# A change to a kernel

A Trainium2 kernel in raw Bass. Each change is traced through the code before it is run; then its result is given, and at the end why.

## The inputs

From the reference program:

~~~python
D_MODEL = 1024
BATCH = 1
SEQ = 256
DEPTH = 2
HEAD_DIM = 64
H_SB = 4
H_FOX = 4
H_MLA = 4
H_DIL = 4
N_HEADS_OUT = H_SB + H_FOX + H_MLA + H_DIL
D_MIX = N_HEADS_OUT * HEAD_DIM
Q_BLOCK = 128
ROPE_THETA = 10000.0
MLA_Q_LORA = 256
MLA_KV_LORA = 128
MLA_NOPE = 64
MLA_ROPE = 32
MLA_V = HEAD_DIM
DIL_BRANCHES = ((128, 1), (512, 4), (2048, 16))
N_BR = len(DIL_BRANCHES)
N_SB = 3 * H_SB * HEAD_DIM
N_FOX = 3 * H_FOX * HEAD_DIM + H_FOX
N_MLA = MLA_Q_LORA + MLA_KV_LORA + MLA_ROPE
N_DIL = 3 * N_BR * H_DIL * HEAD_DIM
N_IN = N_SB + N_FOX + N_MLA + N_DIL
N_GROUPS = 4
EXPERTS_PER_GROUP = 4
N_EXPERTS = N_GROUPS * EXPERTS_PER_GROUP
TOP_K = 2
D_EXPERT = 512
MOE_BLOCK = 256
LN_EPS = 1e-5
RMS_EPS = 1e-6
D_FF = ((8 * D_MODEL // 3 + 127) // 128) * 128
FFN_HALF = 0.5
N_SUB = 3
ML_HEADS = 4
ML_QK = D_MODEL // 2
ML_V = D_MODEL
ML_DK = ML_QK // ML_HEADS
ML_DV = ML_V // ML_HEADS
ML_CHUNK = 64
ML_IN = 2 * ML_QK + 2 * ML_V + 2 * ML_HEADS
MB_EXPAND = 2
MB_GROUPS = 4
def setup_inputs(seed=0):
    out = dict(first_inputs(seed))
    for name, value in second_inputs(seed + 1).items():
        if name != "x":
            out[name + "_2"] = value
    return out
def setup_inputs(seed=0):
    import zlib
    import numpy as np
    out = dict(_drawn_inputs(seed))
    spreads = {}
    factors = {'b_forget': 3.361,
     'g_cq': 7.152,
     'g_ckv': 5.346,
     'g_head': 4.293,
     'b_group': 8.0,
     'b_expert': 8.0,
     'mb_conv_b_2': 8.0,
     'mb_D_2': 3.714}
    for name, (base, spread) in spreads.items():
        noise = np.random.default_rng([zlib.crc32(name.encode()), seed]).standard_normal(out[name].shape)
        drawn = base * np.exp(spread * noise) if base else spread * noise
        out[name] = __import__('jax').numpy.asarray(drawn.astype(out[name].dtype))
    for name, factor in factors.items():
        out[name] = (out[name] * factor).astype(out[name].dtype)
    return out
~~~

## The kernel

This version passes the check below. Parts that the changes do not touch are left out, as marked.

~~~python
from contextlib import ExitStack, contextmanager
import numpy as np
import concourse.bass as bass
from concourse import mybir
F32 = mybir.dt.float32
F32R = mybir.dt.float32r
ALU = mybir.AluOpType
ACT = mybir.ActivationFunctionType
AX = mybir.AxisListType.X
P = 128
RAW = 3
SPLIT = 2
PIECE = 2048
# ... lines 14 to 18 left out
    def at(self, more=0, times=1, per=1):
        value = times * ((self.count + more) // per)
        for i, n in self.around:
            value = i * (n * times // per) + value
        return value
    def add(self, n=1):
        self.count += n
# ... lines 26 to 29 left out
        self.raw, self.piece, self.proj = Tally(), Tally(), Tally()
        self.tr_act, self.tr_dve, self.turn, self.row = Tally(), Tally(), Tally(), Tally()
        self.y, self.mlp, self.head = Tally(), Tally(), Tally()
        self.group, self.gathered, self.block = Tally(), Tally(), Tally()
        self.even, self.odd, self.fixed, self.chunk = Tally(), Tally(), Tally(), Tally()
        self.ada, self.over, self.root, self.stick = Tally(), Tally(), Tally(), Tally()
        self.pe_step, self.act_step, self.dve_step = Tally(), Tally(), Tally()
# ... lines 37 to 40 left out
        self.ahead = 0
    def counts(self):
        return tuple(x.count for x in self.all)
    def add(self, **more):
        for name, n in more.items():
            self.all[TALLIES.index(name)].add(n)
    @contextmanager
    def loop(self, engine, n, per):
        before = self.counts()
# ... lines 50 to 102 left out
def build(nc, A, out):
    S, D = A["x"].shape[1:]
    L = A["w_in"].shape[0]
    NT = S // P
    KD = D // P
    E, FE = A["w1"].shape[1], A["w1"].shape[3]
    DFF = A["ffn_w1_2"].shape[3]
    HD = 64
    ALPHA = (2.0 * L) ** 0.25
    N_IN = A["w_in"].shape[2]
    FOX, MLA, DIL = 768, 1540, 1956
    DQ, DKV, DR = 256, 128, 32
    ML_HEADS, ML_DK, ML_DV = 4, 128, 256
# ... lines 116 to 119 left out
    with ctx:
        def sb(name, shape):
            return ctx.enter_context(nc.sbuf_tensor(name, shape, F32))
        def sem(name):
            return ctx.enter_context(nc.semaphore(name))
        def at(name, shape, dtype, where):
            return nc.alloc_sbuf_tensor_at(name, shape, dtype, offset=where)
# ... lines 127 to 135 left out
        X = sb("X", [P, NT, D])
        Y = sb("Y", [P, NT, D])
        proj_all, proj_at = region("proj", NT * N_IN)
        feat_all, feat_at = region("feat", 28 * S)
        wide, wide_at = region("wide", 4096)
        heads_all, heads_at = region("heads", 6 * 384)
        temp = sb("temp", [P, 3072])
        kv_all, kv_at = region("kv", NT * 512)
        kv = kv_all[:, :].rearrange("p (t n) -> p t n", t=NT)
        proj = proj_all[:, :].rearrange("p (t n) -> p t n", t=NT)
        feat = feat_all[:, :].rearrange("p (b s) -> p b s", s=S)
        heads = heads_all[:, :].rearrange("p (b n) -> p b n", n=384)
# ... lines 148 to 155 stand in the diff
        latent_l = at("latent_l", [P, 3, S], F32R, heads_at + 4 * 2 * 384)
        mlp_silu = proj_all[:, 0:1024].rearrange("p (t n) -> p t n", t=NT)
        mlp_h = proj_all[:, 1024:2048].rearrange("p (t n) -> p t n", t=NT)
        hTh = at("hTh", [P, 4, S], F32R, proj_at + 4 * 2048)
        hTl = at("hTl", [P, 4, S], F32R, proj_at + 4 * 3072)
        rTh = at("rTh", [P, 2, S], F32R, proj_at + 4 * 4096)
# ... lines 162 to 185 left out
        ident = sb("ident", [P, P])
# ... lines 187 to 202 left out
        g_head = sb("g_head", [P, L, KD])
# ... lines 204 to 210 left out
        c_feat = sb("c_feat", [P, KD])
        stats = sb("stats", [P, NT, 2, 6])
        mv = sb("mv", [P, NT, 2])
# ... lines 214 to 220 stand in the diff
        nmax = sb("nmax", [P, 24, NT])
        den = sb("den", [P, 24, NT])
        rden = sb("rden", [P, 24, NT])
        ps = ctx.enter_context(nc.psum_tensor("ps", [P, 8, 512], F32))
        w_router = temp[:, 0:L * KD * 20].rearrange("p (l k n) -> p l k n", l=L, k=KD)
        heads_out = wide[:, 0:2048].rearrange("p (t h d) -> p t h d", t=NT, h=16)
        dil_out = wide[:, 2048:3584].rearrange("p (b t h d) -> p b t h d", b=3, t=NT, h=4)
# ... lines 228 to 232 left out
        raw_ready = [sem(f"raw_ready{i}") for i in range(RAW)]
        raw_used = sem("raw_used")
        hi_ready = sem("hi_ready")
        piece_done = sem("piece_done")
        turned = sem("turned")
        turned_hi = sem("turned_hi")
        turned_lo = sem("turned_lo")
        proj_act = sem("proj_moved_by_act")
        proj_dve = sem("proj_moved_by_dve")
# ... lines 242 to 255 left out
        act_did = sem("act_did")
        dve_did = sem("dve_did")
# ... lines 258 to 264 left out
        output_used = sem("output_used")
        ada_added = sem("ada_added")
# ... lines 267 to 341 left out
        mean_ready = sem("mean_ready")
        root_ready = sem("root_ready")
# ... lines 344 to 368 left out
        TAKEN = [(0, 0), (0, 1)]
        for f in range(E - 1):
            TAKEN += [(f + 1, 0), (f + 1, 1), (f, 2)]
        TAKEN += [(E - 1, 2)]
        GROUPS = (0, 2, 1)
        mod_raw = nc.dram_tensor("mod_raw", (L, 9 * D), F32, kind="Internal").ap()
# ... lines 375 to 381 stand in the diff
            blocks, n = source.shape[1:]
            sp.wait_ge(raw_used, t.raw.at(1))
            sp.dma_start(ring[:, slot, 0:blocks * n].rearrange("p (k n) -> p k n", n=n),
                         source).then_inc(raw_ready[slot], 16)
            t.add(raw=1)
        def blocks_of(w):
            return w.rearrange("(k p) n -> p k n", p=P)
        def raw_arrived(eng, t, ahead):
            i = t.raw.count + ahead
            eng.wait_ge(raw_ready[i % RAW], t.raw.at(RAW + ahead, 16, RAW))
        def split_scalar(act, t, n=PIECE, raw_ahead=0):
            raw_arrived(act, t, t.ahead + raw_ahead)
            act.wait_ge(piece_done, t.piece.at(1 + t.ahead))
            i = (t.piece.count + t.ahead) % SPLIT
            j = (t.raw.count + t.ahead + raw_ahead) % RAW
            nc.scalar.copy(w_hi[:, i, 0:n], ring[:, j, 0:n]).then_inc(hi_ready, 1)
            t.ahead += 1
        def split_vector(dve, t, n=PIECE, raw_ahead=0):
            dve.wait_ge(hi_ready, t.piece.at(1 + t.ahead))
            i = (t.piece.count + t.ahead) % SPLIT
            j = (t.raw.count + t.ahead + raw_ahead) % RAW
            nc.vector.tensor_tensor(w_lo[:, i, 0:n], ring[:, j, 0:n], w_hi[:, i, 0:n].bitcast(F32),
                                    ALU.subtract).then_inc(raw_used, 1)
            t.ahead += 1
# ... lines 406 to 408 left out
        def split_arrived(pe, t, raw_ahead=0):
            pe.wait_ge(raw_used, t.raw.at(RAW + 1 + raw_ahead))
        def parts(t, n):
            i = t.piece.count % SPLIT
            b = PIECE // n
            return tuple(w[:, i, 0:b * n].rearrange("p (k n) -> p k n", n=n) for w in (w_hi, w_lo))
        def product(out, stat, moving, start, stop):
            (sh, sl), (mh, ml) = stat, moving
            nc.tensor.matmul(out, sh, mh, start=start, stop=False)
            nc.tensor.matmul(out, sh, ml, start=False, stop=False)
            return nc.tensor.matmul(out, sl, mh, start=False, stop=stop)
        def products_ready(eng, t, more=1):
            eng.wait_ge(piece_done, t.piece.at(more + SPLIT))
        KH = KD // 2
        x_lhs = lambda b, tt: (XTh[:, b, tt * P:(tt + 1) * P], XTl[:, b, tt * P:(tt + 1) * P])
        def project_sync(sp, t, w, c0, widths):
            for n in widths:
                for k0 in range(0, w.shape[0], KH * P):
                    load_piece(sp, t, blocks_of(w[k0:k0 + KH * P, c0:c0 + n]))
                c0 += n
                t.add(proj=1)
        def project_tensor(pe, t, lhs, widths, depth=2, arrived=None, behind=None, narrow=None, single={}, between=None):
            first = t.piece.count
            for j, n in enumerate(widths):
                pe.wait_ge(proj_act, t.proj.at(1 if j == 0 else 0))
                pe.wait_ge(proj_dve, t.proj.at(1 if j == 0 else 0))
                for k in range(0 if j in single else depth):
                    split_arrived(pe, t)
                    wh, wl = parts(t, n)
# ... lines 438 to 460 left out
        def project_first(eng, t, split, widths):
            for _ in range(2):
                split(eng, t, KH * widths[0])
        def project_move(eng, t, split, tt, widths, take, depth=2, behind=None, more=0,
# ... lines 465 to 492 left out
        def to_proj(eng, tt, c0, widths):
            starts = [c0 + sum(widths[:j]) for j in range(len(widths))]
            def take(j, src):
                dst = proj[:, tt, starts[j]:starts[j] + widths[j]]
                if tt == 0:
                    return nc.scalar.copy(dst, src)
                return nc.vector.tensor_copy(dst, src)
# ... lines 500 to 544 left out
        def pairs(src, dst, blocks, scale=None):
# ... lines 546 to 553 left out
        def turn_groups(src, high, low, blocks, scale=None):
            reads, moves = [], []
            for b in range(0, blocks, 2):
                got = [x for x in (b, b + 1) if x < blocks]
                reads.append([((x - b) * S + tt * P, src(x, tt)) for x in got for tt in range(NT)])
                if scale is None:
                    n = len(got)
                    join = lambda a: a[:, b:b + n, :].rearrange("p b s -> p (b s)")
                    moves.append([(join(high), join(low), 0, n * S, None)])
                else:
                    moves.append([(high[:, x, :], low[:, x, :], (x - b) * S, (x - b + 1) * S, scale(x))
                                  for x in got])
            return reads, moves
        def x_groups(buf):
            return turn_groups(lambda b, tt: buf[:, tt, b * P:(b + 1) * P], XTh, XTl, KD)
        def turn_tensor(pe, t, groups):
            for g, blocks in enumerate(groups):
                pe.wait_ge(turned_lo, t.turn.at(1))
                for c, src in blocks:
                    last = nc.tensor.transpose(ps[:, 4 + g % 2, c:c + P], src, ident[:, :])
                last.then_inc(turned, 1)
                t.add(turn=1)
            pe.wait_ge(turned_lo, t.turn.at(2))
        def turn_scalar(act, t, groups):
            for g, moves in enumerate(groups):
                act.wait_ge(turned, t.turn.at(1))
                for high, low, c0, c1, scale in moves:
                    src = ps[:, 4 + g % 2, c0:c1]
                    if scale is None:
                        last = nc.scalar.copy(high, src)
                    else:
                        last = nc.scalar.activation(high, src, ACT.Copy, scale=scale)
                last.then_inc(turned_hi, 1)
                t.add(turn=1)
        def turn_vector(dve, t, groups):
            for g, moves in enumerate(groups):
                dve.wait_ge(turned_hi, t.turn.at(1))
                for high, low, c0, c1, scale in moves:
                    src = ps[:, 4 + g % 2, c0:c1]
                    if scale is None:
                        last = nc.vector.tensor_tensor(low, src, high.bitcast(F32), ALU.subtract)
                    else:
                        last = nc.vector.scalar_tensor_tensor(low, src, scale, high.bitcast(F32), ALU.mult,
                                                              ALU.subtract)
                last.then_inc(turned_lo, 1)
                t.add(turn=1)
# ... lines 600 to 610 left out
        def rsqrt_scalar(act, t, n):
            act.wait_ge(dve_did, t.dve_step.at())
            nc.scalar.activation(rs[:, 1, 0:n], rs[:, 0, 0:n], ACT.Ln)
# ... lines 614 to 622 stand in the diff
            t.add(root=1)
        def softplus_vector(dve, t, n):
            u, e, l, s, m, o = (small[:, i, 0:n] for i in (0, 1, 2, 3, 4, 5))
            nc.vector.scalar_tensor_tensor(s, u, -1.0, u, ALU.mult, ALU.max).then_inc(dve_did, 1)
            t.add(dve_step=1, act_step=1)
            dve.wait_ge(act_did, t.act_step.at())
# ... lines 629 to 642 left out
        def softplus_scalar(act, t, n):
# ... lines 644 to 646 left out
            nc.scalar.activation(small[:, 2, 0:n], small[:, 1, 0:n], ACT.Ln, bias=1.0).then_inc(act_did, 1)
            t.add(dve_step=1, act_step=1)
        def layer_norm_vector(dve, t):
# ... lines 650 to 657 left out
            nc.vector.tensor_scalar(rs[:, 0, 0:NT], mv[:, :, 1], 1e-5, None, ALU.add).then_inc(mean_ready, 1)
# ... lines 659 to 686 left out
        def mlp_up_tensor(pe, t, n, arrived=None):
            for m in range(2):
                k = n // 256
                for i in range(k):
                    split_arrived(pe, t)
                    wh, wl = parts(t, n)
# ... lines 693 to 713 left out
        def mlp_down_tensor(pe, t, n, high, low, halves=(0, 1)):
            if halves[0] == 0:
                pe.wait_ge(hT_ready, t.mlp.at(1))
            for h in halves:
                split_arrived(pe, t)
                wh, wl = parts(t, 512)
# ... lines 720 to 727 left out
                last.then_inc(piece_done, 1)
                t.add(y=1, raw=1, piece=1)
        def silu_scalar(act, t, n):
            act.wait_ge(piece_done, t.piece.at(n // 256 + SPLIT))
# ... lines 732 to 739 left out
        def h_vector(dve, t, n):
            dve.wait_ge(silu_done, t.mlp.at(1))
            dve.wait_ge(piece_done, t.piece.at(2 * (n // 256) + SPLIT))
            nc.vector.tensor_tensor(mlp_h[:, :, 0:n], mlp_silu[:, :, 0:n], ps[:, 2:4, 0:n],
                                    ALU.mult).then_inc(h_ready, 1)
        def mlp_turn_vector(dve, t, n, high, low):
            dve.wait_ge(hT_hi, t.mlp.at())
            w = n // P
            nc.vector.tensor_tensor(low[:, 0:w, :].rearrange("p b s -> p (b s)"),
                                    ps[:, 4:4 + w // 2, :].rearrange("p b n -> p (b n)"),
                                    high[:, 0:w, :].rearrange("p b s -> p (b s)").bitcast(F32),
                                    ALU.subtract).then_inc(hT_ready, 1)
        def y_vector(dve, t, h, weight, piece, behind_first=None):
            for tt in range(NT):
                if tt == 0:
                    dve.wait_ge(y_ready, t.y.at(1))
                else:
                    dve.wait_ge(piece_done, t.piece.at(piece + SPLIT))
# ... lines 758 to 762 left out
            t.add(y=1)
        ADA_PIECES = 36
        def ada_row(j, m):
# ... lines 766 to 771 stand in the diff
            for i in range(first, last):
                g, k = i // KD, i % KD
                if g < 4:
                    load_piece(sp, t, by_row[:, k, g % 2, 4 * (g // 2):4 * (g // 2) + 4, :])
                else:
                    load_piece(sp, t, w[:, 2 * k:2 * k + 2, 8 * D:9 * D])
        def ada_tensor(pe, t, first, last):
            for i in range(first, last):
                g, k = i // KD, i % KD
                if k == 0:
                    pe.wait_ge(ada_added, t.ada.at(1))
# ... lines 783 to 794 left out
                done_.then_inc(raw_used, 1)
                t.add(raw=1)
                if k == KD - 1 or i == ADA_PIECES - 1:
                    t.add(ada=1)
        def ada_vector(dve, t, l, g):
# ... lines 800 to 807 stand in the diff
                last = nc.vector.tensor_tensor(to, to, ps[where, 7, :], ALU.add)
            last.then_inc(ada_added, 1)
            t.add(ada=1)
        def stage_sync(sp, t, w1, w3, w2, n):
            up_sync(sp, t, w1, n)
            up_sync(sp, t, w3, n)
# ... lines 814 to 918 left out
        def expert_sync(sp, t, l):
# ... lines 920 to 922 left out
            for u in range(3 * E):
# ... lines 924 to 927 left out
                elif u > 3:
                    f, part = TAKEN[u - 4]
# ... lines 930 to 949 left out
        def mod_pool(pool, o, c):
            l, s = c // 3, c % 3
            here = slice(16 * c, 16 * (c + 1))
            if o == 1:
                if c == 0:
                    pool.wait_ge(ada_added, 1 + 5 * L)
# ... lines 956 to 984 left out
            elif o == 5:
                pool.dma_start(mod_rows[c].rearrange("r (c n) -> c r n", n=64), mod_sum[here]).then_inc(mod_stored, 16)
        def over_pool(pool, l):
# ... lines 988 to 993 stand in the diff
                last = nc.gpsimd.tensor_tensor(Xl[:, tt, :, :], X[:, tt, :].rearrange("p (f j) -> p j f", j=KD),
                                               Xh[:, tt, :, :].bitcast(F32), ALU.subtract)
            last.then_inc(xl_ready, 1)
# ... lines 997 to 1023 left out
        def expert_tensor(pe, t):
# ... lines 1025 to 1055 left out
            def turn(f):
# ... lines 1057 to 1077 left out
            def over_up(o, c):
# ... lines 1079 to 1082 left out
                for j in range(4 * a, 4 * a + 4):
                    for hf in range(2):
                        at_ = (j % 4) * 512 + hf * 256
# ... lines 1086 to 1251 left out
        def attention_sync(sp, t, l):
            w, of_latents = A["w_in"][l], {UQ: A["w_uq"][l], UKV: A["w_ukv"][l]}
            unit = 0
            for j, n in enumerate(W_IN):
                if j in of_latents:
                    pieces = [of_latents[j]]
                else:
                    pieces = [w[k * KH * P:(k + 1) * KH * P, W_AT[j]:W_AT[j] + n] for k in range(2)]
                for piece in pieces:
                    if unit - 2 in ADA_UNITS:
                        i = ADA_UNITS.index(unit - 2)
                        ada_sync(sp, t, l, i, i + 1)
# ... lines 1264 to 1276 stand in the diff
                return proj[:, tt, c:c + P]
            reads, _ = pairs(lambda b, tt: src(first + b, tt), lambda b: feat[:, first + b, :], last - first)
            moves = [[(feat[:, b:b + 2, :].rearrange("p b s -> p (b s)"), P, 0, 2 * S, None)]
# ... lines 1280 to 1293 left out
        def take_in(tt):
            move = nc.scalar.copy if tt == 0 else nc.vector.tensor_copy
            def take(j, src):
                if j in (UQ, UKV):
                    return move((q_mla if j == UQ else kv)[:, tt, :], src)
                return move(proj[:, tt, W_AT[j]:W_AT[j] + W_IN[j]], src)
            return take
        def attention_prepare_tensor(pe, t):
# ... lines 1302 to 1311 left out
            def stick_scores(h):
                pe.wait_ge(stick_read, t.stick.at(h - 1 if h >= 2 else 0))
                if h == 0:
                    transposed(pe, t)
                    pe.wait_ge(ada_added, t.ada.at(1))
# ... lines 1317 to 1330 left out
            def behind(j):
                if j == 2:
                    pe.wait_ge(proj_act, t.proj.at())
                    pe.wait_ge(proj_dve, t.proj.at())
# ... lines 1335 to 1378 left out
        def attention_prepare_scalar(act, t, l):
            def behind(j):
# ... lines 1381 to 1414 left out
        def rotate(dve, x1, x2, cos, sin, shape, at=(temp[:, 768:1536], temp[:, 1536:2304])):
# ... lines 1416 to 1432 left out
        def attention_prepare_vector(dve, t, l):
# ... lines 1434 to 1486 left out
            def behind(j):
# ... lines 1488 to 1516 left out
                elif j == 9:
                    transposed_move_vector(dve, t, input_blocks(4, 8)[1])
                    transposed_move_vector(dve, t, mla_blocks()[1])
                    dve.wait_ge(act_did, t.act_step.at(1))
# ... lines 1521 to 1537 left out
        def stick_tensor(pe, t):
            pe.wait_ge(act_did, t.act_step.at(4))
# ... lines 1540 to 1550 left out
        def head_list():
# ... lines 1552 to 1556 left out
            for h in range(4):
                out.append(dict(q=20 + h, k=24 + h, base=0, n=96, scale=96 ** -0.5, mask=0, forget=None,
                                v=lambda tt, h=h: kv[:, tt, h * P + 64:(h + 1) * P],
                                out=heads_out[:, :, 8 + h, :]))
            for n in range(12):
                out.append(dict(q=8 + n // 2, k=14 + n // 2, base=(n % 2) * HD, n=HD, scale=HD ** -0.5,
                                mask=1 + n // 4, forget=None,
                                v=lambda tt, n=n: proj[:, tt, DIL + 1536 + n * HD:DIL + 1536 + (n + 1) * HD],
                                out=dil_out[:, n // 4, :, n % 4, :]))
# ... lines 1566 to 1577 stand in the diff
                if p >= 2:
                    pe.wait_ge(logits_ready, t.head.at(2 * p - 2))
                last = {}
# ... lines 1581 to 1597 left out
            def turn(i):
                pe.wait_ge(probs_ready, t.head.at(i + 1))
                if i >= 2:
                    pe.wait_ge(probsT_ready, t.head.at(i - 1))
# ... lines 1602 to 1605 left out
            def output(i):
                pe.wait_ge(probsT_ready, t.head.at(i + 1))
                if i >= 1:
                    pe.wait_ge(output_used, t.head.at(i))
# ... lines 1610 to 1612 left out
            turn(0)
            for i in range(NH):
                if i % 2 == 0 and i + 4 < NH:
# ... lines 1616 to 1627 stand in the diff
                    act.wait_ge(probs_turned, t.head.at(i - 1))
                for tt, (c0, c1) in enumerate(((0, P), (P, 384))):
                    last = nc.scalar.activation(probs(i)[:, c0:c1], logits(i)[:, c0:c1], ACT.Exp,
                                                bias=nmax[:, i, tt:tt + 1], accum_out=den[:, i, tt:tt + 1])
                last.then_inc(probs_ready, 1)
            def move(i):
                act.wait_ge(probs_turned, t.head.at(i + 1))
                if i >= 2:
                    act.wait_ge(output_ready, t.head.at(i - 1))
                nc.scalar.copy(probsT(i), ps[:, 2 + i % 2, 0:384]).then_inc(probsT_ready, 1)
            exponentials(0)
# ... lines 1639 to 1645 stand in the diff
                dve.wait_ge(scores_ready, t.head.at(i + 1))
                if i >= 2:
                    dve.wait_ge(probs_ready, t.head.at(i - 1))
                nc.vector.scalar_tensor_tensor(logits(i), ps[:, scores_bank(i), 0:384], HEADS[i]["scale"],
# ... lines 1650 to 1655 left out
            def use(i):
                dve.wait_ge(output_ready, t.head.at(i + 1))
                nc.vector.reciprocal(rden[:, i, :], den[:, i, :])
                dve.drain()
# ... lines 1660 to 1665 stand in the diff
                if i + 2 < NH:
# ... lines 1667 to 1766 stand in the diff
            pe.wait_ge(params_ready, t.block.at(N_BLOCKS, per=N_BLOCKS))
            for b in range(KD):
                last = product(ps[0:20, 0, 0:S], (wr_h[:, 0, b, :], wr_l[:, 0, b, :]), (XTh[:, b, :], XTl[:, b, :]),
                               start=(b == 0), stop=(b == KD - 1))
# ... lines 1771 to 1785 left out
        def route_scalar(act, t):
            turn_scalar(act, t, x_groups(X)[1])
            nc.scalar.copy(Xh[:, :, :, :], X[:, :, :].rearrange("p t (f j) -> p t j f", j=KD)).then_inc(xh_ready, 1)
            g = small[:, 1, 0:8]
            act.wait_ge(dve_did, t.dve_step.at(2))
            nc.scalar.activation(g, g, ACT.Exp).then_inc(act_did, 1)
            d = small[:, 2, 0:2]
            act.wait_ge(dve_did, t.dve_step.at(4))
            nc.scalar.activation(d, d, ACT.Exp).then_inc(act_did, 1)
            t.add(pe_step=3, act_step=2, dve_step=4)
        def route_vector(dve, t, l):
# ... lines 1797 to 1826 left out
            TT(gexp, glog, wide_(first, 4), ALU.subtract).then_inc(dve_did, 1)
            dve.wait_ge(act_did, t.act_step.at(1))
# ... lines 1829 to 1875 left out
            total = src
# ... lines 1877 to 1898 left out
        def over_vector(dve, t, l):
            TT, TS = nc.vector.tensor_tensor, nc.vector.tensor_scalar
            before, ranked = route[:, 176:192], rank[:, 0:16]
            total = route[:, 160:176]
# ... lines 1903 to 1933 left out
        def first_layer_tensor(pe, t, l):
# ... lines 1935 to 1937 left out
            layer_norm_tensor(pe, t, l, LN1G)
            route_tensor(pe, t, l)
            expert_tensor(pe, t)
# ... lines 1941 to 1947 stand in the diff
            expert_scalar(act, t)
            layer_norm_scalar(act, t)
        def first_layer_vector(dve, t, l):
# ... lines 1951 to 1964 left out
        def norm_pool(pool, k, at):
# ... lines 1966 to 1968 left out
            nc.gpsimd.tensor_tensor(rs[:, 2, at:at + 1], rs[:, 0, at:at + 1], half[:, 0:1],
                                    ALU.pow).then_inc(norm_ready, 1)
# ... lines 1971 to 1996 left out
        def before_tensor(pe, t, n):
            projected(pe, t)
            for g in range(4):
# ... lines 2000 to 2004 left out
                last.then_inc(turned, 1)
                t.add(turn=1)
        TURNED_ORDER = (0, 2, 1, 3)
        def x_arrived(pe, t, k, tt):
            pe.wait_ge(turned_lo, t.turn.at(2 - 3 + 2 * k + tt))
# ... lines 2010 to 2070 left out
        def ffn_sync(sp, t, l, f):
            w1, w3, w2 = A["ffn_w1_2"][l, f], A["ffn_w3_2"][l, f], A["ffn_w2_2"][l, f]
# ... lines 2073 to 2103 left out
        def mlstm_tensor(pe, t):
            def turn(src, bank):
# ... lines 2106 to 2180 left out
            def o_unit(i):
# ... lines 2182 to 2185 left out
                wh, wl = parts(t, 512)
# ... lines 2187 to 2194 left out
            def out_part(i, hh):
# ... lines 2196 to 2198 left out
                wh, wl = parts(t, 512)
# ... lines 2200 to 2221 left out
            def behind(j):
# ... lines 2223 to 2271 left out
        def mlstm_scalar(act, t):
            def take(j, src):
                if j == ML_G:
                    nc.scalar.copy(gateT, ps[0:8, 2, 0:S]).then_inc(gates_moved, 1)
                    return nc.scalar.copy(small[0:1, 7, 63:64], ones[0:1, 0:1])
                return ml_take(0)(j, src)
            def behind(j):
# ... lines 2279 to 2282 left out
                elif j == 3:
                    act.wait_ge(ml_turned, 2)
                    nc.scalar.activation(kT[:, 0:2, :].rearrange("p b s -> p (b s)"), ps[:, 4, :], ACT.Copy,
                                         scale=ML_DK ** -0.5).then_inc(ml_turned_out, 1)
# ... lines 2287 to 2306 left out
            def high(h):
                for b in (2 * h, 2 * h + 1):
                    act.wait_ge(ml_gated, h + 1)
                    nc.scalar.activation(OTh[:, b, :], ml_y[:, b, :], ACT.Copy,
                                         scale=ml_norm[:, b:b + 1]).then_inc(ml_high, 1)
# ... lines 2312 to 2351 left out
        def mlstm_vector(dve, t):
# ... lines 2353 to 2379 left out
            def behind(j):
# ... lines 2381 to 2391 left out
            def take(j, src):
                if j == ML_G:
                    return nc.vector.tensor_copy(small[0:1, 7, 62:63], ones[0:1, 0:1])
                return ml_take(1)(j, src)
# ... lines 2396 to 2552 left out
        def mamba_tensor(pe, t):
            m_lhs = lambda b, tt: (MTh[:, b, tt * P:(tt + 1) * P], MTl[:, b, tt * P:(tt + 1) * P])
            def turn(u):
# ... lines 2556 to 2603 left out
            def half_unit(i, tt):
                if tt == 0:
                    split_arrived(pe, t)
                wh, wl = parts(t, 512)
# ... lines 2608 to 2631 left out
            def unit(i):
                half_unit(i, 0)
                half_unit(i, 1)
            def behind(j):
# ... lines 2636 to 2721 left out
        def mamba_take(eng, tt):
            move = nc.scalar.copy if tt == 0 else nc.vector.tensor_copy
            def take(j, src):
                if j == DT:
                    return move(tok32(dt_tok)[:, tt, :], src)
                u = chunk_of.index(j)
                if u >= 2:
                    eng.wait_ge(conv_turned, u - 1)
                return move(staged[:, u % 2, tt, :], src)
# ... lines 2731 to 2749 left out
        def mamba_scalar(act, t):
# ... lines 2751 to 2756 left out
            def first_tap(u):
# ... lines 2758 to 2760 left out
                for m in range(4 * u, 4 * u + 4):
                    b = conv_block(m)
                    nc.scalar.activation(conv_acc[:, m % 8, :], turned_block(u, m % 4), ACT.Copy,
                                         scale=conv_w[:, 3, b:b + 1]).then_inc(conv_first, 1)
# ... lines 2765 to 3150 left out
def kernel(**inputs):
# ... lines 3152 to 3156 left out
    A = {name: nc.dram_tensor(f"in_{name}", a.shape, F32, kind="ExternalInput").ap()
# ... lines 3158 to 3162 left out
~~~

## The check

Each version is built for the chip and then run in the instruction-level simulator with its race detector on. The run must end, and the outputs must be finite and agree with the reference within bounds. A version can fail by a data race, a semaphore race, a deadlock, NaN or inf, wrong values, a read of memory that it has not written, or a refusal by the build. The simulator fills memory that was never written with NaN and refuses most reads of bytes that still belong to an earlier tile. The race detector takes semaphore waits and drains, with what follows from them, as order. Queue order serves between TensorE's matmuls and transposes, except in the row-tile case below; on another engine it does not order a compute instruction's write after an earlier compute instruction's read, whatever the distance. It also counts as data races, when nothing orders them, two engines on one PSUM bank and 32-partition quadrant, reads included; two matmuls from different row tiles of one tiling mode into one bank and quadrant; and two Pool instructions in which different Q7 cores both read or both write the same 16 partitions, the cores being counted from each operand's start partition. A wait on an engine's compute instruction covers its earlier compute instructions. Most reads of SBUF or PSUM bytes last written under another tensor's name are refused, padding included.

## Change 1, to the kernel above

~~~diff
--- before.py
+++ after.py
@@ -148,8 +148,8 @@
         K4 = 4 * KD * S
         XTh = at("XTh", [P, KD, S], F32R, wide_at)
         XTl = at("XTl", [P, KD, S], F32R, wide_at + K4)
-        OTh = at("OTh", [P, KD, S], F32R, feat_at)
-        OTl = at("OTl", [P, KD, S], F32R, feat_at + K4)
+        OT = [[at(f"OT{n}{part}", [P, blocks, S], F32R, proj_at + 4 * (N_IN * part + c)) for part in range(2)]
+              for n, blocks, c in (("a", 6, DIL), ("b", 2, 0))]
         MTh = at("MTh", [P, 2 * KD, S], F32R, feat_at)
         MTl = at("MTl", [P, 2 * KD, S], F32R, proj_at)
         latent_h = at("latent_h", [P, 3, S], F32R, heads_at + 4 * 4 * 384)
@@ -214,7 +214,7 @@
         rs = sb("rs", [P, 3, 32])
         row_base = sb("row_base", [P, L, 4])
         part_weight = sb("part_weight", [96, 1])
-        half = sb("half", [P, 8])
+        half = sb("half", [P, 24])
         y_row = ctx.enter_context(nc.sbuf_tensor("y_row", [P, 2, NT], mybir.dt.int32))
         small = sb("small", [P, 12, 64])
         lse = sb("lse", [P, 5, 8])
@@ -375,7 +375,7 @@
         mod_rows = nc.dram_tensor("mod_rows", (3 * L, 3, D), F32, kind="Internal").ap()
         ybuf = nc.dram_tensor("ybuf", (N_BLOCKS * 64, D), F32, kind="Internal").ap()
         MOE = (3, 12, 23, 8, 8, 16, 42, 5, 7)
-        LAYER = (60, 24, 13, 7, 7, 14, 4, 0, 0, 5, 10, 22, 20) + MOE + (3, 8)
+        LAYER = (60, 24, 13, 7, 7, 14, 4, 0, 0, 5, 9, 21, 20) + MOE + (5, 8)
         SYNC_LAYER = (60, 24, 13, 0, 0, 0, 0, 0, 0, 0, 0, 0, 0) + MOE + (0, 0)
         def load_piece(sp, t, source):
             slot = t.raw.count % RAW
@@ -614,9 +614,10 @@
             act.drain()
             nc.scalar.activation(rs[:, 2, 0:n], rs[:, 1, 0:n], ACT.Exp, scale=-0.5).then_inc(act_did, 1)
             t.add(act_step=1)
-        def root_pool(pool, n):
+        def root_pool(pool, n, at=0):
             pool.wait_ge(mean_ready, roots[0] + 1)
-            nc.gpsimd.tensor_tensor(rs[:, 2, 0:n], rs[:, 0, 0:n], half[:, 0:n], ALU.pow).then_inc(root_ready, 1)
+            nc.gpsimd.tensor_tensor(rs[:, 2, at:at + n], rs[:, 0, at:at + n], half[:, 0:n],
+                                    ALU.pow).then_inc(root_ready, 1)
             roots[0] += 1
         def root_arrived(dve, t):
             dve.wait_ge(root_ready, t.root.at(1))
@@ -766,6 +767,8 @@
             return 32 * j + m + (19 if j == 0 else 0)
         ADA_UNITS, ADA_IN_HEADS = range(4, 12), 28
         ADA_FIRST = len(ADA_UNITS)
+        RING = (list(range(8, 25)) + [(0, 0), 25, (1, 0), 26, 27, 28, (0, 1), 29, 30, 31, (1, 1), 32, 33, 34, 35])
+        OUT_UNITS = [x for x in RING if isinstance(x, tuple)]
         def ada_sync(sp, t, l, first, last):
             w = A["ada_w_2"][l].rearrange("(p k) n -> p k n", k=KD)
             by_row = w.rearrange("p k (i h n) -> p k h i n", h=2, n=512)
@@ -800,8 +803,7 @@
             if g == 0:
                 dve.wait_ge(raw_used, t.raw.at(RAW + 1))
             else:
-                behind = 0 if KD * (g + 1) <= ADA_IN_HEADS else 2
-                dve.wait_ge(raw_used, t.raw.at(RAW + min(KD * (g + 1), ADA_PIECES) - ADA_FIRST + behind))
+                dve.wait_ge(raw_used, t.raw.at(RAW + RING.index(min(KD * (g + 1), ADA_PIECES) - 1) + 1))
             parts_ = [(slice(0, P), g % 2)] if g < 4 else [(slice(32, 64), 0), (slice(64, 96), 1)]
             for where, h in parts_:
                 to = rows[where, l, h * 512:(h + 1) * 512]
@@ -988,6 +990,8 @@
             up = [A[n].rearrange("l e (r j) n -> (l e r) (j n)", j=4) for n in ("w1", "w3")]
             down = A["w2"].rearrange("l e (r q) n -> (l e r) (q n)", q=2)
             root_pool(pool, 4)
+            root_pool(pool, 24)
+            root_pool(pool, 8, 24)
             root_pool(pool, NT)
             pool.wait_ge(xh_ready, l + 1)
             for tt in range(NT):
@@ -1264,13 +1268,14 @@
                     load_piece(sp, t, blocks_of(piece))
                     unit += 1
                 t.add(proj=1)
-            ada_sync(sp, t, l, ADA_FIRST, ADA_IN_HEADS)
             w = A["w_out"][l]
-            for k in range(2):
-                load_piece(sp, t, blocks_of(w[k * KH * P:(k + 1) * KH * P, 0:512]))
-            t.add(proj=1)
-            ada_sync(sp, t, l, ADA_IN_HEADS, ADA_PIECES)
-            project_sync(sp, t, w, 512, [512])
+            for x in RING:
+                if x in OUT_UNITS:
+                    j, k = x
+                    load_piece(sp, t, blocks_of(w[k * KH * P:(k + 1) * KH * P, j * 512:(j + 1) * 512]))
+                else:
+                    ada_sync(sp, t, l, x, x + 1)
+            t.add(proj=2)
         def input_blocks(first, last):
             def src(b, tt):
                 c = b * P if b < 4 else FOX + (b - 4) * P if b < 8 else DIL + (b - 8) * P
@@ -1566,12 +1571,65 @@
             return out
         HEADS = head_list()
         NH = len(HEADS)
+        lse3 = lse[:, 0:3, :].rearrange("p b (h t) -> p b h t", t=NT)
+        DIL0 = NH - 12
         logits = lambda i: heads[:, i % 2, :]
         probs = lambda i: heads[:, 2 + i % 2, :]
         probsT = lambda i: heads[:, 4 + i % 2, :]
         scores_bank = lambda i: (0, 1, 4, 5)[i % 4]
         output_in = ps[:, 6, 0:2 * HD]
-        ADA_AT_HEAD = range(ADA_FIRST, ADA_IN_HEADS + 1)
+        TURN_AT, SQUARE_AT, SPLIT_AT = (17, 18, 19), 8, (16, 17)
+        OUT_BANK = (0, 1, 4, 5)
+        early, late = heads_out[:, :, 0:12, :], heads_out[:, :, 12:16, :]
+        early_sq = temp[:, 0:1536].rearrange("p (t n) -> p t n", t=NT)
+        late_sq = temp[:, 0:512].rearrange("p (t n) -> p t n", t=NT)
+        def ada_in_ring(pe, t, i):
+            n = RING.index(i)
+            t.add(raw=n)
+            pe.wait_ge(raw_used, t.raw.at(RAW))
+            ada_tensor(pe, t, i, i + 1)
+            t.add(raw=-n - 1)
+        def out_split_scalar(act, t, unit):
+            split_scalar(act, t, raw_ahead=RING.index(OUT_UNITS[unit]) - t.ahead)
+        def out_split_vector(dve, t, unit):
+            n = RING.index(OUT_UNITS[unit])
+            dve.wait_ge(raw_used, t.raw.at(RAW + n))
+            split_vector(dve, t, raw_ahead=n - t.ahead)
+        def turned_out(part, b):
+            return OT[0][part][:, b, :] if b < 6 else OT[1][part][:, b - 6, :]
+        def turn_out_tensor(pe, t, g):
+            for i in range(2):
+                for tt in range(NT):
+                    c = tt * D + (2 * g + i) * P
+                    last = nc.tensor.transpose(ps[:, OUT_BANK[g], i * S + tt * P:i * S + (tt + 1) * P],
+                                               wide[:, c:c + P], ident[:, :])
+            last.then_inc(turned, 1)
+            t.add(turn=1)
+        def turn_out_scalar(act, t, g, l):
+            act.wait_ge(turned, t.turn.at(1))
+            for i in range(2):
+                last = nc.scalar.activation(turned_out(0, 2 * g + i), ps[:, OUT_BANK[g], i * S:(i + 1) * S], ACT.Copy,
+                                            scale=g_head[:, l, 2 * g + i:2 * g + i + 1])
+            last.then_inc(turned_hi, 1)
+            t.add(turn=1)
+        def turn_out_vector(dve, t, g, l):
+            dve.wait_ge(turned_hi, t.turn.at(1))
+            for i in range(2):
+                last = nc.vector.scalar_tensor_tensor(turned_out(1, 2 * g + i), ps[:, OUT_BANK[g], i * S:(i + 1) * S],
+                                                      g_head[:, l, 2 * g + i:2 * g + i + 1],
+                                                      turned_out(0, 2 * g + i).bitcast(F32), ALU.mult, ALU.subtract)
+            last.then_inc(turned_lo, 1)
+            t.add(turn=1)
+        def head_means_vector(dve, sq, c, n):
+            nc.vector.tensor_reduce(small[:, 7, c:c + n], sq.rearrange("p t (h d) -> p t h d", d=HD), AX, ALU.add)
+            dve.drain()
+            nc.vector.tensor_scalar(rs[:, 0, c:c + n], small[:, 7, c:c + n], 1.0 / HD, 1e-6, ALU.mult,
+                                    ALU.add).then_inc(mean_ready, 1)
+        def head_roots_vector(dve, t, of, c, n):
+            root_arrived(dve, t)
+            root = rs[:, 2, c:c + n].rearrange("p (t h) -> p t h", t=NT).unsqueeze(3)
+            nc.vector.tensor_tensor(of, of, root.to_broadcast([P, NT, n // NT, HD]), ALU.mult)
+            dve.drain().then_inc(dve_did, 1)
         def softmax_heads_tensor(pe, t):
             def scores(p):
                 both = (2 * p, 2 * p + 1)
@@ -1616,12 +1674,15 @@
                     scores(i // 2 + 2)
                 if i + 1 < NH:
                     turn(i + 1)
-                ada_tensor(pe, t, ADA_AT_HEAD[i], ADA_AT_HEAD[i + 1])
+                ada_in_ring(pe, t, ADA_FIRST + i)
                 if i == 0:
                     stick_tensor(pe, t)
                 output(i)
+                if i in TURN_AT:
+                    pe.wait_ge(dve_did, t.dve_step.at(1))
+                    turn_out_tensor(pe, t, TURN_AT.index(i))
             t.add(head=NH)
-        def softmax_heads_scalar(act, t):
+        def softmax_heads_scalar(act, t, l):
             def exponentials(i):
                 act.wait_ge(logits_ready, t.head.at(i + 1))
                 if i >= 2:
@@ -1639,7 +1700,18 @@
             for i in range(NH):
                 if i + 1 < NH:
                     exponentials(i + 1)
+                if i == NH - 2:
+                    act.wait_ge(dve_did, t.dve_step.at(2))
+                    nc.scalar.activation(lse[:, 0:3, :], lse[:, 0:3, :], ACT.Exp).then_inc(act_did, 1)
                 move(i)
+                if i == SQUARE_AT:
+                    act.wait_ge(output_used, t.head.at(8))
+                    nc.scalar.activation(early_sq, early.rearrange("p t h d -> p t (h d)"),
+                                         ACT.Square).then_inc(act_did, 1)
+                if i in SPLIT_AT:
+                    out_split_scalar(act, t, SPLIT_AT.index(i))
+                if i in TURN_AT:
+                    turn_out_scalar(act, t, TURN_AT.index(i), l)
             t.add(head=NH)
         def softmax_heads_vector(dve, t, l):
             def mask(i):
@@ -1660,6 +1732,42 @@
                 nc.vector.tensor_tensor(HEADS[i]["out"], output_in.rearrange("p (t d) -> p t d", t=NT),
                                         rden[:, i, :].unsqueeze(2).to_broadcast([P, NT, HD]),
                                         ALU.mult).then_inc(output_used, 1)
+            TT = nc.vector.tensor_tensor
+            least, total = lse[:, 3, :], lse[:, 4, :]
+            nm = [nmax[:, DIL0 + 4 * b:DIL0 + 4 * b + 4, :].rearrange("p h t -> p (h t)") for b in range(3)]
+            weights = lambda b: lse3[:, b, :, :].rearrange("p h t -> p t h").unsqueeze(3).to_broadcast([P, NT, 4, HD])
+            def mix_exponents():
+                dve.drain()
+                TT(least, nm[0], nm[1], ALU.min)
+                dve.drain()
+                TT(least, least, nm[2], ALU.min)
+                dve.drain()
+                for b in range(3):
+                    last = TT(lse[:, b, :], least, nm[b], ALU.subtract)
+                last.then_inc(dve_did, 1)
+            def mix_others():
+                dve.wait_ge(act_did, t.act_step.at(2))
+                TT(lse[:, 0:3, :].rearrange("p b n -> p (b n)"), lse[:, 0:3, :].rearrange("p b n -> p (b n)"),
+                   den[:, DIL0:NH, :].rearrange("p h t -> p (h t)"), ALU.mult)
+                dve.drain()
+                TT(total, lse[:, 0, :], lse[:, 1, :], ALU.add)
+                dve.drain()
+                TT(total, total, lse[:, 2, :], ALU.add)
+                dve.drain()
+                nc.vector.reciprocal(total, total)
+                dve.drain()
+                TT(lse[:, 0:3, :], lse[:, 0:3, :], total.unsqueeze(1).to_broadcast([P, 3, 8]), ALU.mult)
+                dve.drain()
+                for b in range(2):
+                    TT(dil_out[:, b], dil_out[:, b], weights(b), ALU.mult)
+                dve.drain()
+                TT(dil_out[:, 0], dil_out[:, 0], dil_out[:, 1], ALU.add)
+            def mix_last():
+                dve.drain()
+                TT(dil_out[:, 2], dil_out[:, 2], weights(2), ALU.mult)
+                dve.drain()
+                TT(late, dil_out[:, 0], dil_out[:, 2], ALU.add)
+                dve.drain().then_inc(dve_did, 1)
             mask(0)
             mask(1)
             for i in range(NH):
@@ -1667,100 +1775,84 @@
                     mask(i + 2)
                 if i == 0:
                     stick_vector(dve, t)
+                if i == NH - 1:
+                    mix_others()
                 use(i)
-                if ADA_AT_HEAD[i + 1] in (16, 24):
-                    ada_vector(dve, t, l, ADA_AT_HEAD[i + 1] // KD - 1)
+                if (ADA_FIRST + i + 1) % KD == 0:
+                    ada_vector(dve, t, l, (ADA_FIRST + i + 1) // KD - 1)
+                if i == SQUARE_AT + 1:
+                    dve.wait_ge(act_did, t.act_step.at(1))
+                    head_means_vector(dve, early_sq, 0, 24)
+                if i == SQUARE_AT + 2:
+                    head_roots_vector(dve, t, early, 0, 24)
+                if i in SPLIT_AT:
+                    out_split_vector(dve, t, SPLIT_AT.index(i))
+                if i == NH - 3:
+                    mix_exponents()
+                if i == NH - 1:
+                    mix_last()
+                if i in TURN_AT:
+                    turn_out_vector(dve, t, TURN_AT.index(i), l)
             t.add(head=NH)
-        OUT = [512, 512]
-        lse3 = lse[:, 0:3, :].rearrange("p b (h t) -> p b h t", t=NT)
-        DIL0 = NH - 12
-        def head_blocks(l):
-            src = lambda b, tt: wide[:, tt * D + b * P:tt * D + (b + 1) * P]
-            return turn_groups(src, OTh, OTl, KD, lambda b: g_head[:, l, b:b + 1])
-        o_lhs = lambda b, tt: (OTh[:, b, tt * P:(tt + 1) * P], OTl[:, b, tt * P:(tt + 1) * P])
         def attention_finish_tensor(pe, t, l):
-            pe.wait_ge(raw_used, t.raw.at(RAW + 2))
-            t.add(raw=2)
-            ada_tensor(pe, t, ADA_IN_HEADS, ADA_PIECES)
-            t.add(raw=-2)
-            pe.wait_ge(dve_did, t.dve_step.at(5))
-            turn_tensor(pe, t, head_blocks(0)[0])
-            project_tensor(pe, t, o_lhs, OUT)
-            t.add(act_step=4, dve_step=5)
+            def unit(n):
+                j, k = OUT_UNITS[n]
+                pe.wait_ge(raw_used, t.raw.at(RAW + RING.index(OUT_UNITS[n]) + 1))
+                wh, wl = parts(t, 512)
+                for tt in range(NT):
+                    s = slice(tt * P, (tt + 1) * P)
+                    for b in range(KH):
+                        at_ = k * KH + b
+                        last = product(ps[:, 2 * j + tt, :], (turned_out(0, at_)[:, s], turned_out(1, at_)[:, s]),
+                                       (wh[:, b, :], wl[:, b, :]), start=(k == 0 and b == 0),
+                                       stop=(k == 1 and b == KH - 1))
+                last.then_inc(piece_done, 1)
+                t.add(piece=1)
+            pe.wait_ge(turned_lo, t.turn.at(1))
+            unit(0)
+            ada_in_ring(pe, t, 28)
+            pe.wait_ge(dve_did, t.dve_step.at(4))
+            turn_out_tensor(pe, t, 3)
+            unit(1)
+            for i in (29, 30, 31):
+                ada_in_ring(pe, t, i)
+            pe.wait_ge(turned_lo, t.turn.at(2))
+            unit(2)
+            for i in range(32, ADA_PIECES):
+                ada_in_ring(pe, t, i)
+            unit(3)
+            t.add(raw=len(RING), proj=2, act_step=3, dve_step=4, root=2)
         def attention_finish_scalar(act, t, l):
-            t.add(raw=ADA_IN_HEADS - ADA_FIRST)
-            project_first(act, t, split_scalar, OUT)
-            t.add(raw=ADA_PIECES - ADA_IN_HEADS, ada=5)
-            act.drain()
-            nc.scalar.activation(lse[:, 0:3, :].rearrange("p b n -> p (b n)"),
-                                 den[:, DIL0:NH, :].rearrange("p h t -> p (h t)"), ACT.Ln).then_inc(act_did, 1)
-            act.wait_ge(dve_did, t.dve_step.at(1))
-            nc.scalar.activation(lse[:, 0:3, :], lse[:, 0:3, :], ACT.Exp).then_inc(act_did, 1)
             act.wait_ge(dve_did, t.dve_step.at(3))
-            nc.scalar.activation(temp[:, 0:2048], wide[:, 0:2048], ACT.Square).then_inc(act_did, 1)
-            t.add(act_step=3, dve_step=4)
-            rsqrt_scalar(act, t, 32)
-            t.add(dve_step=1)
-            turn_scalar(act, t, head_blocks(l)[1])
-            def take(j, src):
-                return nc.scalar.copy(Y[:, 0, j * 512:(j + 1) * 512], src)
-            project_move(act, t, split_scalar, 0, OUT, take)
+            nc.scalar.activation(late_sq, late.rearrange("p t h d -> p t (h d)"), ACT.Square).then_inc(act_did, 1)
+            turn_out_scalar(act, t, 3, l)
+            out_split_scalar(act, t, 2)
+            out_split_scalar(act, t, 3)
+            for j in range(2):
+                act.wait_ge(piece_done, t.piece.at(3 + j + SPLIT))
+                nc.scalar.copy(Y[:, 0, j * 512:(j + 1) * 512], ps[:, 2 * j, :]).then_inc(proj_act, 1)
+            t.ahead = 0
+            t.add(raw=len(RING), piece=4, proj=2, act_step=3, dve_step=4, ada=5, root=2)
         def attention_finish_vector(dve, t, l):
-            m, total = lse[:, 3, :], lse[:, 4, :]
-            t.add(raw=ADA_IN_HEADS - ADA_FIRST)
-            dve.wait_ge(raw_used, t.raw.at(RAW))
-            project_first(dve, t, split_vector, OUT)
-            t.add(raw=ADA_FIRST - ADA_IN_HEADS)
-            dve.wait_ge(act_did, t.act_step.at(1))
-            nm = nmax[:, DIL0:NH, :].rearrange("p (b h) t -> p b (h t)", b=3)
-            nc.vector.tensor_tensor(lse[:, 0:3, :], lse[:, 0:3, :], nm, ALU.subtract)
-            dve.drain()
-            nc.vector.tensor_tensor(m, lse[:, 0, :], lse[:, 1, :], ALU.max)
-            dve.drain()
-            nc.vector.tensor_tensor(m, m, lse[:, 2, :], ALU.max)
-            dve.drain()
-            nc.vector.tensor_tensor(lse[:, 0:3, :], lse[:, 0:3, :], m.unsqueeze(1).to_broadcast([P, 3, 8]),
-                                    ALU.subtract).then_inc(dve_did, 1)
-            dve.wait_ge(act_did, t.act_step.at(2))
-            nc.vector.tensor_tensor(total, lse[:, 0, :], lse[:, 1, :], ALU.add)
-            dve.drain()
-            nc.vector.tensor_tensor(total, total, lse[:, 2, :], ALU.add)
-            dve.drain()
-            nc.vector.reciprocal(total, total)
-            dve.drain()
-            nc.vector.tensor_tensor(lse[:, 0:3, :], lse[:, 0:3, :], total.unsqueeze(1).to_broadcast([P, 3, 8]),
-                                    ALU.mult)
-            dve.drain().then_inc(dve_did, 1)
-            for b in range(3):
-                w = lse3[:, b, :, :].rearrange("p h t -> p t h").unsqueeze(3).to_broadcast([P, NT, 4, HD])
-                nc.vector.tensor_tensor(dil_out[:, b], dil_out[:, b], w, ALU.mult)
-            dve.drain()
-            nc.vector.tensor_tensor(dil_out[:, 0], dil_out[:, 0], dil_out[:, 1], ALU.add)
-            dve.drain()
-            nc.vector.tensor_tensor(heads_out[:, :, 12:16, :], dil_out[:, 0], dil_out[:, 2], ALU.add)
-            dve.drain().then_inc(dve_did, 1)
+            dve.wait_ge(act_did, t.act_step.at(3))
+            head_means_vector(dve, late_sq, 24, 8)
+            head_roots_vector(dve, t, late, 24, 8)
+            turn_out_vector(dve, t, 3, l)
+            out_split_vector(dve, t, 2)
             ada_vector(dve, t, l, 3)
-            dve.wait_ge(act_did, t.act_step.at(3))
-            nc.vector.tensor_reduce(small[:, 7, 0:32], temp[:, 0:2048].rearrange("p (n d) -> p n d", d=HD),
-                                    AX, ALU.add)
-            dve.drain()
-            nc.vector.tensor_scalar(rs[:, 0, 0:32], small[:, 7, 0:32], 1.0 / HD, 1e-6, ALU.mult,
-                                    ALU.add).then_inc(dve_did, 1)
-            dve.wait_ge(act_did, t.act_step.at(4))
-            w3 = wide[:, 0:2048].rearrange("p (n d) -> p n d", d=HD)
-            nc.vector.tensor_tensor(w3, w3, rs[:, 2, 0:32].unsqueeze(2).to_broadcast([P, 32, HD]), ALU.mult)
-            dve.drain().then_inc(dve_did, 1)
-            t.add(act_step=4, dve_step=5)
-            ahead, t.ahead = t.ahead, 0
+            out_split_vector(dve, t, 3)
+            def take(j):
+                s = slice(j * 512, (j + 1) * 512)
+                dve.wait_ge(piece_done, t.piece.at(3 + j + SPLIT))
+                nc.vector.scalar_tensor_tensor(Y[:, 1, s], X[:, 1, s], ALPHA, ps[:, 2 * j + 1, :], ALU.mult,
+                                               ALU.add).then_inc(proj_dve, 1)
+            take(0)
             ada_vector(dve, t, l, 4)
-            t.add(raw=ADA_PIECES - ADA_FIRST)
-            t.ahead = ahead
-            turn_vector(dve, t, head_blocks(l)[1])
-            def take(j, src):
-                s = slice(j * 512, (j + 1) * 512)
-                return nc.vector.scalar_tensor_tensor(Y[:, 1, s], X[:, 1, s], ALPHA, src, ALU.mult, ALU.add)
-            project_move(dve, t, split_vector, 1, OUT, take)
+            take(1)
+            t.ahead = 0
+            t.add(raw=len(RING), piece=4, proj=1, act_step=3, dve_step=4)
             projected(dve, t)
+            t.add(proj=1)
             nc.vector.scalar_tensor_tensor(Y[:, 0, :], X[:, 0, :], ALPHA, Y[:, 0, :], ALU.mult, ALU.add)
         def route_tensor(pe, t, l):
             x_transpose_tensor(pe, t, X)
@@ -1941,7 +2033,7 @@
             layer_norm_tensor(pe, t, l, LN2G)
         def first_layer_scalar(act, t, l):
             attention_prepare_scalar(act, t, l)
-            softmax_heads_scalar(act, t)
+            softmax_heads_scalar(act, t, l)
             attention_finish_scalar(act, t, l)
             layer_norm_scalar(act, t)
             route_scalar(act, t)
~~~

### Trace

**1. Hunks in order.**
- OTh/OTl at `feat_at` become OTa (6 blocks) and OTb (2 blocks) inside `proj`.
- `half` grows from 8 to 24 columns.
- LAYER: two entries fall by one, 10→9 and 22→21, and one rises, 3→5.
- `root_pool` gains `at`.
- `RING` and `OUT_UNITS` fix the load order, and `ada_vector` waits by RING index.
- `over_pool` gains two root calls.
- `attention_sync` loads by RING.
- New helpers split, turn, square and scale head blocks, on banks 0, 1, 4, 5 and `temp`.
- The head loops take this work in, and branch mixing is rewritten.
- The three finish functions are rewritten (banks 0–3, `piece_done`, `proj_act`, `proj_dve`, Y).

**2. New names.** N_IN = 768+772+416+2304 = 4260 and DIL = 1956. OTa covers proj columns 1956 to 3492 of each token half; dilated values start at 3492. OTb covers 0 to 512, below FOX at 768. Does a live reader remain? Dilated heads take q and k from `feat[8+..]`, and values lie outside both ranges. Every block is written by `turn_out_scalar`/`turn_out_vector` under the OT name before `unit` reads it. The transposes that emptied these columns are in omitted lines.

**3. RING.** Indices 0–16 are ada 8–24; (0,0)=17, 25=18, (1,0)=19, 26–28=20–22, (0,1)=23, 29–31=24–26, (1,1)=27, 32–35=28–31. The length is 32 = 28+4, as before. `ada_in_ring` adds n, `ada_tensor` adds 1, then −n−1, net 0. Can PE and DVE increments of `raw_used` swap? PE waits RAW+n before item n, and `out_split_vector` waits RAW+n too, so the increments are serial. `ada_vector`: g=1 gives 7+1=8, g=2 gives 16, g=3 gives 27, g=4 gives 32. These match the items needed.

**4. Deadlock through the heads.** NH = 20.
- Head 0: ada 8, index 0. Head 8: ada 16, after the g=1 vector work of head 7.
- Head 17: ada 25, index 18, needs split 17. DVE does that at head 16 after `use(16)`; its `hi_ready` comes from ACT after `move(16)`, and PE's `output(16)` is already issued.
- Head 18: ada 26, index 20, needs split 19, done by DVE at head 17 after ada 25.
- ACT at head 18 waits for `dve_did` 2, given by `mix_exponents` at head 17 before `turn_out_vector(0)`. It needs nothing PE does later.
- Head 19: ada 27 follows 26. No cycle appears.

**5. Finish order.** PE: unit 0, ada 28, wait `dve_did` 4, turn 3, unit 1, ada 29. Ada 29 (index 24) needs split 2 by DVE, whose ACT half waits `piece_done` for unit 0 only. Ada 32 needs split 3 and the g=3 `ada_vector`, both on DVE before `take(0)`; split 3's ACT half needs unit 1, already issued. This does not hang.

**6. Step counts.** `dve_did`: early scaling 1, exponents 2, `mix_last` 3, late scaling 4. `act_did`: early square 1, lse Exp 2, late square 3. The waits 1/2/3/4 and 1/2/3 match, and the LAYER changes (10→9, 22→21, root 3→5) agree. `mean_ready` and `root_ready` pair with `root_pool(24)` and `root_pool(8, 24)`. `half[:, 0:24]` is wide enough; its fill is in omitted lines.

**7. PSUM.** Scores of heads 16–19 use banks 0, 1, 4, 5. Turn 0 at head 17 writes bank 0: PE's `turn(18)` followed `probs_ready` 19, hence mask 18 and mask 16 on DVE. Turns 1 and 2 reuse banks 1 and 4 the same way, and turn 3 uses bank 5 after mask 19. Unit 0 overwrites banks 0 and 1 after `turned_lo` `at(1)` with PE count 3. From `turn_tensor`, `at(2)` means all done, so `at(1)` means groups 0 and 1 are read. Unit 1 takes banks 2 and 3 after `output(19)` waited for `probsT_ready` 20, so `move(19)` has read. Unit 2 needs blocks 4–7 and waits `at(2)` with count 4. These uses close.

**8. Mixing arithmetic.** `least − nm_b` equals max_b − M, and multiplying Exp by `den` replaces Ln. The result is algebraically the old weight. `den` of head 19 precedes the lse Exp on ACT, and `act_did` covers it. Drains separate the dependent DVE operations.

**9. Reduce shape.** `tensor_reduce` takes [P,2,12,64] and writes `small[:, 7, 0:24]`. The element count of 24 agrees, and the pattern fits three free dims. Whether the builder compares ranks is not shown, so a small refusal risk remains.

**10. Final Y accesses.** ACT copies `Y[:, 0, 0:512]` after unit 2 and `Y[:, 0, 512:1024]` after unit 3, each `.then_inc(proj_act, 1)`. DVE ends with `t.add(..., proj=1, ...)`, `projected(dve, t)`, `t.add(proj=1)`, then an operation over all of `Y[:, 0, :]`. How many ACT copies does `projected` cover? Its body is in omitted lines, but the removed code bounds it. There DVE ran `project_move` over `OUT = [512, 512]`, matching PE, ACT and sync which count proj by 2, then called `projected` at base+2. The same whole-row operation followed, needing both copies. The wait could not demand more than both without hanging, so at base+2 it meant exactly two. Now the tally stands at base+1 at the call; with `at(more)` computing from the count, each threshold is one lower. It is met after ACT's first copy.

**11. Another order for the second copy?** DVE `take(1)` waits for `piece_done` of unit 3. ACT's second copy waits for the same value, so the two run side by side; that wait orders PE before both, not ACT before DVE. `dve.wait_ge(act_did, ...)` refers to the late square, earlier on ACT. `ada_vector(4)` waits on `raw_used`, incremented by PE and DVE; split 3 on ACT precedes the copies. Nothing remains, and DVE both reads and rewrites `Y[:, 0, 512:1024]` while ACT may be writing it. The architecture page of the Trainium skill states that engines run in parallel and meet only through semaphores, so nothing implicit closes this.

**12. Weighing.** The ring, the banks of step 7, step counts and mixing close. The reduce shape is a minor build risk. The proj tally being one short at `projected` leaves ACT's second copy of Y unordered with DVE's last operation, on every schedule as a detector of ordering sees it. The forecast is a data race on Y's second half in the first attention finish.

Verdict before the run: it fails with a data race (chance of passing: 12 in 100).

### Result

The version was refused by the build.

~~~text
AssertionError: SBUF tensor OTa0_51 offset=98064 not aligned to 32
  line 3252, in kernel: build(nc, A, out)
  line 151, in build: OT = [[at(f"OT{n}{part}", [P, blocks, S], F32R, proj_at + 4 * (N_IN * part + c)) for part in range(2)]
  line 126, in at: return nc.alloc_sbuf_tensor_at(name, shape, dtype, offset=where)
~~~

## Trying a fix

The message puts `OTa0` at byte 98064, 16 past a multiple of 32. `OT` adds 4 * 1956 = 7824 to `proj_at`, hence 90240, which is aligned. `OTa1` adds 24864 and is aligned; `OTb1` adds 17040 and would be refused next. Starts have to be multiples of 8 floats. Up, `OTa0` would hit values at column 3492, so it goes down to 1952, over MLA columns; `OTb1` goes up to column 4, over stick values used at head 0. The change also deleted names that later layers need: `mlstm_scalar` writes `OTh`, and left-out lines of `mlstm_tensor` read `o_lhs`; `OUT` is restored as a possible third. Steps 10 and 11 name the short `proj` tally at `projected`, which has to stand at two.

~~~diff
--- before.py
+++ after.py
@@ -149,6 +149,8 @@
         XTh = at("XTh", [P, KD, S], F32R, wide_at)
         XTl = at("XTl", [P, KD, S], F32R, wide_at + K4)
-        OT = [[at(f"OT{n}{part}", [P, blocks, S], F32R, proj_at + 4 * (N_IN * part + c)) for part in range(2)]
-              for n, blocks, c in (("a", 6, DIL), ("b", 2, 0))]
+        OTh = at("OTh", [P, KD, S], F32R, feat_at)
+        OTl = at("OTl", [P, KD, S], F32R, feat_at + K4)
+        OT = [[at(f"OT{n}{part}", [P, blocks, S], F32R, proj_at + 32 * ((N_IN * part + c + 7) // 8))
+               for part in range(2)] for n, blocks, c in (("a", 6, DIL - 4), ("b", 2, 0))]
         MTh = at("MTh", [P, 2 * KD, S], F32R, feat_at)
         MTl = at("MTl", [P, 2 * KD, S], F32R, proj_at)
@@ -1795,4 +1797,6 @@
                     turn_out_vector(dve, t, TURN_AT.index(i), l)
             t.add(head=NH)
+        OUT = [512, 512]
+        o_lhs = lambda b, tt: (OTh[:, b, tt * P:(tt + 1) * P], OTl[:, b, tt * P:(tt + 1) * P])
         def attention_finish_tensor(pe, t, l):
             def unit(n):
@@ -1851,7 +1855,6 @@
             take(1)
             t.ahead = 0
-            t.add(raw=len(RING), piece=4, proj=1, act_step=3, dve_step=4)
+            t.add(raw=len(RING), piece=4, proj=2, act_step=3, dve_step=4)
             projected(dve, t)
-            t.add(proj=1)
             nc.vector.scalar_tensor_tensor(Y[:, 0, :], X[:, 0, :], ALPHA, Y[:, 0, :], ALU.mult, ALU.add)
         def route_tensor(pe, t, l):
~~~

The four byte offsets become 7808, 24864, 0 and 17056, all multiples of 32, and `OTa` stays at or below column 3492. The extra columns should be dead by the first turn. The restored names have their old meaning, and `projected` again sees the tally it had before the change. Left-out readers of `proj`, the fill of `half` and the rank of the `tensor_reduce` operands remain as risks, but passing is more likely than not. Chance of passing: 64 in 100.

The patched version failed with a data race.

~~~text
RaceCondition: Single-core race (core 0)
READ(rows) without proper synchronization with prior op WRITE(rows) which is DVE instruction #275, but this READ is only synchronized with DVE instructions through #273.
Prior Instruction I-11544 : DVE TensorTensor out=[dt.float32@rows_set:R[DVE_tmp_11549][[2048, 32], [1, 512]]] in=[dt.float32@rows_set:R[DVE_tmp_11549][[2048, 32], [1, 512]], dt.float32@ps_set+134656:[[4096, 32], [1, 512]]] op=AluOpType.add 
Current Instruction I-3573 :  PE Matmult out=[dt.float32@ps_set+3072:[[4096, 128], [1, 512]]] in=[dt.float32@rows_set:R[PE_tmp_3571][[2048, 128], [1, 512]], dt.float32@ident_set:[[128, 128], [0, 128]]] start_tensor_calc=True stop_tensor_calc=True tile_size=(128, 128) tile_position=(0, 0) 
~~~

### A second try, on top of the first

The first try cleared the refusal; the run now reaches a race that it hid. DVE #275 adds `ps` at 134656 = 32 * 4096 + 3584, so partitions 32 to 63 of bank 7, into `rows`: the first add of `ada_vector(dve, t, l, 4)`. PE reads `rows` after the attention finish, likely in `layer_norm_tensor`. Before #275 stand `take(0)`, #274, and split 3, #273, which is PE's last wait, through `raw_used` in `unit(3)`. The old finish ran this add before `turn_vector`, so `turned_lo` covered it; the change moved it behind. PE needs a wait on `ada_added`, which the second add raises. `mod_pool` waits for 1 + 5 * L, so `t.ada.at(1)` after item 35 means all groups. At the finish's end it covers every later reader on PE.

~~~diff
--- before.py
+++ after.py
@@ -1826,4 +1826,5 @@
                 ada_in_ring(pe, t, i)
             unit(3)
+            pe.wait_ge(ada_added, t.ada.at(1))
             t.add(raw=len(RING), proj=2, act_step=3, dve_step=4, root=2)
         def attention_finish_scalar(act, t, l):
~~~

The wait orders PE's reads of `rows`, and its next use of bank 7, after both adds of group 4. It cannot hang: DVE reaches them after `take(0)`, which needs only unit 2, and item 35, both already issued by PE. No count changes. Another order that the old finish gave by the way may be missing in left-out lines, and values have not been compared yet; still, a pass is somewhat more likely than a failure. Chance of passing: 64 in 100.

The patched version passed the check.

The run confirms the alignment, the restored names and the last wait together; the patched version was not run on a chip. It cures the faults. The wait stands before all of PE's following work, whether or not that work reads `rows`. No run tested the `proj=2` hunk alone. The first try guessed at left-out lines: that `mlstm_tensor` reads `o_lhs`, that `OUT` might be needed, and that the MLA and stick columns are dead.

## Why change 1 failed

The rule comes from the builder's message: a placed SBUF tensor starts at a multiple of 32 bytes. The Trainium skill's page on SBUF asks only that an operand start at a multiple of its element size, so the message's rule is an additional one. Before the change `OTh` and `OTl` kept it: they stood at `feat_at` and `feat_at + K4`, and K4 = 4 * 8 * 256 = 8192 = 256 × 32.

The second fault has another rule: a read on one engine of what another engine wrote needs a wait that covers the write. A wait on an earlier instruction of the writer, such as a split, says nothing of the adds queued behind it.

On a chip. The build refuses this version, so no program exists and nothing reaches a chip.

The trace in hindsight. Step 2 went wrong. It turned `proj_at + 4 * (N_IN * part + c)` into proj columns and asked only about live readers; the byte offsets were never reduced, so any offset was assumed to be placeable. The printed code gave a hint: the other visible placements at `proj_at`, `heads_at` and `wide_at` add 0 or multiples of 32, such as `4 * 2048` or `4 * 4 * 384`. Since `OTb0` sits at `proj_at` and `OTa0` 7824 bytes later, both cannot be multiples of 32, whatever `proj_at` is.

Step 5 placed the split before `take(0)` but looked only for a hang. It did not ask which wait lets PE read `rows` after the adds of group 4, which the change had moved behind the splits. That race showed once the build passed.

Steps 1 and 2 followed the new names `OTa` and `OTb` but did not ask who else uses the deleted `OTh`. The printed `mlstm_scalar` still writes `OTh[:, b, :]`, so with the alignment alone mended the build would have ended on a name that is not defined.

Step 9 looked for a refusal in the reduce shape; the patched version keeps that shape and passed.

The fault of steps 10 and 11, `proj=1` before `projected(dve, t)`, was never run, because the build ended first and the first try already mended it. The patched version adds `proj=2` before the call.

To carry over. When a change places a tensor at a computed byte offset inside another region, reduce every offset the loop yields modulo 32, the alignment the builder's message demands of placed SBUF tensors. Two placements that differ by an amount not divisible by 32 cannot both pass. When a change moves a write behind the instruction whose wait used to cover it, find the wait that its readers on other engines now rest on.
